# A change to a kernel

A Trainium2 kernel in raw Bass. Each change is traced through the code before it is run; then its result is given, and at the end why.

## The inputs

From the reference program:

~~~python
D_MODEL = 2048
BATCH = 1
SEQ = 256
DEPTH = 1
POOL_WINDOWS = (2, 4, 8, 16)
POOL_GROUPS = 4
POOL_GROUP_DIM = D_MODEL // 16
POOL_WIDTH = POOL_GROUPS * POOL_GROUP_DIM
GDN_HEAD_DIM = 128
GDN_HEADS = (3 * D_MODEL // 8) // GDN_HEAD_DIM
GDN_WIDTH = GDN_HEADS * GDN_HEAD_DIM
GDN_CONV = 4
GDN_CHUNK = 64
LRU_BLOCK_DIM = 128
LRU_WIDTH = D_MODEL - POOL_WIDTH - GDN_WIDTH
LRU_BLOCKS = LRU_WIDTH // LRU_BLOCK_DIM
LRU_CONV = 4
LRU_C = 8.0
IN_SIZES = (POOL_WIDTH, GDN_WIDTH, GDN_WIDTH, GDN_WIDTH, GDN_WIDTH, GDN_HEADS, GDN_HEADS, LRU_WIDTH, LRU_WIDTH)
IN_COLS = POOL_WIDTH + 4 * GDN_WIDTH + 2 * GDN_HEADS + 2 * LRU_WIDTH
D_FF = 3 * D_MODEL
FFN_CONV = 3
EPS = 1e-6
DEPTH_2 = 2
CHUNK = 64
Q_BLOCK = 128
N_BRANCH = 3
BRANCH_WIDTH = D_MODEL // 2
A_NOPE = 128
A_ROPE = 64
A_V = 128
A_HEADS = BRANCH_WIDTH // A_V
A_Q_RANK = D_MODEL // 4
A_KV_RANK = D_MODEL // 8
A_ROPE_THETA = 10000.0
B_DK = 64
B_DV = 128
B_HEADS = BRANCH_WIDTH // B_DV
B_ROT = B_DK // 4
def setup_inputs(seed=0):
    out = dict(first_inputs(seed))
    for name, value in second_inputs(seed + 1).items():
        if name != "x":
            out[name + "_2"] = value
    return out
def setup_inputs(seed=0):
    import zlib
    import numpy as np
    out = dict(_drawn_inputs(seed))
    spreads = {}
    factors = {'norm1_w': 3.225,
     'pool_b': 8.0,
     'gdn_norm_w': 5.776,
     'lru_conv_b': 2.809,
     'lru_ba': 8.0,
     'lru_bx': 8.0,
     'norm2_w': 3.378,
     'g_pre_2': 4.1,
     'a_g_cq_2': 8.0,
     'a_g_ckv_2': 8.0,
     'a_g_q_2': 8.0,
     'a_g_k_2': 8.0,
     'b_g_q_2': 8.0,
     'b_g_k_2': 8.0,
     'b_g_sub_2': 8.0,
     'c_g_q_2': 8.0,
     'c_g_k_2': 8.0,
     'c_rel_bias_2': 4.687}
    for name, (base, spread) in spreads.items():
        noise = np.random.default_rng([zlib.crc32(name.encode()), seed]).standard_normal(out[name].shape)
        drawn = base * np.exp(spread * noise) if base else spread * noise
        out[name] = jnp.asarray(drawn.astype(out[name].dtype))
    for name, factor in factors.items():
        out[name] = (out[name] * factor).astype(out[name].dtype)
    return out
~~~

## The kernel

This version passes the check below. Parts that the changes do not touch are left out, as marked.

~~~python
from contextlib import ExitStack
import concourse.bass as bass
import numpy as np
from concourse import mybir
F32 = mybir.dt.float32
F32R = mybir.dt.float32r
ALU = mybir.AluOpType
ACT = mybir.ActivationFunctionType
LN_EXP = "natural_log_exp_and_others"
GELU_TANH = "gelu_apprx_tanh_and_others"
SIGMOID = "sigmoid_and_others"
P = 128
SEQ = 256
# ... lines 14 to 30 left out
NH = 8
# ... lines 32 to 62 left out
def first_constants():
    t = np.arange(P)
    chunk = t // GC
    upto = ((t[:, None] <= t[None, :]) & (chunk[:, None] == chunk[None, :])).astype(np.float32)
    levels = []
    for b in (1, 2, 4, 8, 16, 32):
        pair = t // (2 * b)
        low = ((pair[:, None] == pair[None, :]) & ((t // b)[:, None] % 2 == 1) & ((t // b)[None, :] % 2 == 0))
        levels.append((low.T if b == 1 else low).astype(np.float32))
    return np.concatenate([upto] + levels, 1)
def shared_constants():
    t = np.arange(P)
    return np.concatenate([np.eye(P, dtype=np.float32), np.ones((P, P), np.float32),
                           (t[:, None] // 64 == t[None, :] // 64).astype(np.float32)], 1)
def pool_counts():
    pos = np.arange(SEQ)
    inv = np.stack([1.0 / np.minimum(pos + 1, w) for w in POOL_WINDOWS]).astype(np.float32)
    return np.ascontiguousarray(np.broadcast_to(inv[None], (P, 4, SEQ)))
def build_program(nc, t, out):
    with ExitStack() as ctx:
        S = Semaphores(nc)
# ... lines 84 to 103 left out
        bank = [ctx.enter_context(nc.psum_tensor(f"bank{i}", [P, 512], F32)) for i in range(2)]
# ... lines 105 to 157 left out
        def of(buf, base=0):
            return lambda k: (buf[:, base + k, 0:SEQ], buf[:, base + k, SEQ:2 * SEQ])
# ... lines 160 to 169 left out
        def square_tile(act, j, k, b, gain=None):
            at_least(act, "tile_acc", (KT - 1) * j + k - 1)
            act.activation(sqx[:, b % 2, 0:SEQ].unsqueeze(1), x[:, bass.ds(k, 1), :], ACT.Square).then_inc(S["tile_sq"], 1)
            if gain is not None:
                act.activation(sqx[:, b % 2, SEQ:2 * SEQ].unsqueeze(1), x[:, bass.ds(k, 1), :], ACT.Square, scale=gain).then_inc(S["tile_sq2"], 1)
# ... lines 175 to 207 left out
def first_block(nc, t, ctx, S, g):
# ... lines 209 to 212 left out
    bank, m, shared, mixed = g["bank"], g["m"], g["shared"], g["mixed"]
# ... lines 214 to 217 left out
    with ExitStack() as scope:
        def buf(name, cols, dtype=F32):
            return sb(name, cols, dtype, scope)
# ... lines 221 to 240 left out
        rs = buf("rs", [2, SEQ])
# ... lines 242 to 265 left out
        la, lt, lh = sig[:, 2:4, :], sq, rs
# ... lines 267 to 270 left out
        pd, py = sig, pre
# ... lines 272 to 341 left out
        def _(act):
# ... lines 343 to 415 left out
            def norm_factor(j):
                act.wait_ge(S["qk_ss"], j + 1)
                act.activation(rs[:, :, :], m[0][:, :].rearrange("p (k s) -> p k s", k=2), ACT.Ln,
                               bias=eps[:, 0:1]).then_inc(S["qk_ln"], 1)
                act.wait_ge(S["qk_ln"], j + 1)
                act.activation(rs[:, :, :], rs[:, :, :], ACT.Exp, scale=-0.5).then_inc(S["qk_rs"], 1)
# ... lines 422 to 424 left out
            def mix(j, side, more=True):
# ... lines 426 to 430 left out
                for k, (src, col) in enumerate(((0, egd), (0, bexpg), (2, beta))):
# ... lines 432 to 450 left out
                act.activation(mixed[:, bass.ds(MIX_GDN + j, 1), 0:SEQ], oy[:, :].unsqueeze(1), ACT.Copy).then_inc(S["mix_hi"], 1)
# ... lines 452 to 566 left out
            def ffn_third(third, last):
                n0 = B_FFN + third * FFN_BODIES
                with act.Fori(0, 8) as i:
                    n = n0 + i
                    for s in range(2):
                        pair = third * 16 + 2 * i + s
                        split_hi(act, n, 2 * s + 1)
                        act.wait_ge(S["ff_u"], pair + 1)
                        act.wait_ge(S[f"ff_prod{s}"], third * 8 + i)
                        act.activation(fg[:, s, :], pre[:, s, :], ACT.Copy,
                                       scale=vec("ffn_conv", 3 * pair + 2)).then_inc(S["ftap0"], 1)
                        act.wait_ge(S["fconv"], 2 * pair + 2)
# ... lines 579 to 585 left out
                        act.activation(mixed[:, bass.ds(2 * i + s, 1), 0:SEQ], fp[:, s, :].unsqueeze(1),
# ... lines 587 to 600 left out
        def _(dve):
# ... lines 602 to 721 left out
            def qk_normed(j):
                dve.wait_ge(S["qk_rs"], j + 1)
                dve.scalar_tensor_tensor(q_t[:, :], pre[:, 0, :], float(P) ** -0.5, rs[:, 0, :], ALU.mult, ALU.mult).then_inc(S["q_normed"], 1)
                dve.tensor_tensor(k_t[:, :], pre[:, 1, :], rs[:, 1, :], ALU.mult).then_inc(S["k_normed"], 1)
            def mix(j, side, more=True):
# ... lines 727 to 734 left out
                dve.tensor_tensor(dd[:, 1, :, :], dec2, upto.unsqueeze(1).broadcast_to([P, 2, P]), ALU.mult).then_inc(S["decm"], 1)
# ... lines 736 to 744 left out
                dve.tensor_tensor(xm[:, :, :], aa[:, 0, :, :], level[0].unsqueeze(1).broadcast_to([P, 2, P]),
                                  ALU.mult).then_inc(S["a1"], 1)
                dve.wait_ge(S["a1"], j + 1)
                dve.tensor_tensor(tu[:, 1, :, :], ident.unsqueeze(1).broadcast_to([P, 2, P]), xm[:, :, :],
# ... lines 749 to 753 left out
                for lev in range(5):
                    k = 5 * j + lev
                    dve.wait_ge(S["lx"], k + 1)
                    dve.tensor_tensor(xm[:, :, :], m[0][:, 0:SEQ].rearrange("p (k s) -> p k s", k=2),
                                      level[1 + lev].unsqueeze(1).broadcast_to([P, 2, P]), ALU.mult).then_inc(S["xm"], 1)
# ... lines 759 to 788 left out
                dve.tensor_tensor(mixed[:, bass.ds(MIX_GDN + j, 1), SEQ:2 * SEQ], oy[:, :].unsqueeze(1),
# ... lines 790 to 950 left out
            def way_out(n, first):
                for b in range(4):
# ... lines 953 to 956 left out
                    dve.tensor_tensor(x[:, ft, :], x[:, ft, :], bank[b % 2][:, 0:SEQ].unsqueeze(1), ALU.add).then_inc(S[f"x_add{b % 2}"], 1)
# ... lines 958 to 965 left out
            def ffn_third(third, last):
                n0 = B_FFN + third * FFN_BODIES
                with dve.Fori(0, 8) as i:
                    n = n0 + i
                    for s in range(2):
                        pair = third * 16 + 2 * i + s
                        split_lo(dve, n, 2 * s + 1)
                        dve.wait_ge(S["unit_done"], 4 * n + 2 * s + 1)
                        dve.wait_ge(S["fconv"], 2 * pair)
                        scaled(dve, pre[:, s, :], bank[0]).then_inc(S["ff_u"], 1)
                        dve.wait_ge(S["ftap0"], pair + 1)
                        for d in (1, 2):
                            if d > 1:
                                dve.wait_ge(S["fconv"], 2 * pair + d - 1)
                            dve.scalar_tensor_tensor(fg[:, s, d:], pre[:, s, 0:SEQ - d], vec("ffn_conv", 3 * pair + 2 - d),
# ... lines 981 to 988 left out
                        dve.wait_ge(S["ff_v"], pair + 1)
                        dve.wait_ge(S["ff_gelu"], pair + 1)
# ... lines 991 to 994 left out
                        dve.tensor_tensor(mixed[:, ft, SEQ:2 * SEQ], fp[:, s, :].unsqueeze(1), mixed[:, ft, 0:SEQ].bitcast(F32),
                                          ALU.subtract).then_inc(S["ff_lo"], 1)
                with dve.Fori(0, 4) as i:
                    n = n0 + 8 + i
                    for b in range(4):
# ... lines 1000 to 1002 left out
                        dve.tensor_tensor(x[:, ft, :], x[:, ft, :], bank[b % 2][:, 0:SEQ].unsqueeze(1), ALU.add).then_inc(S[f"x_add{b % 2}"], 1)
# ... lines 1004 to 1010 left out
        def _(pe):
# ... lines 1012 to 1199 left out
            def ffn_third(third, last):
                n0 = B_FFN + third * FFN_BODIES
                with pe.Fori(0, 8) as i:
                    n = n0 + i
                    for s in range(2):
                        pair = third * 16 + 2 * i + s
                        at_least(pe, "ff_u", pair)
# ... lines 1207 to 1209 left out
                        pe.wait_ge(S["ff_v"], pair)
# ... lines 1211 to 1222 left out
                        if first and b < 2:
                            up_done(third, b)
                        unit(pe, n0 + 8 + i, b, of(mixed), [(bank[b % 2][:, 0:SEQ], 0, KT, True, True)],
                             products(third) if first and b == 0 else None)
                down(0, True)
                with pe.Fori(1, 4) as i:
                    down(i, False)
            with pe.Fori(0, THIRDS - 1) as third:
                ffn_third(third, False)
            ffn_third(THIRDS - 1, True)
L_PRE, L_A, L_B, L_C, L_OUT, L_BODIES = 0, 2, 6, 22, 46, 50
L_COMB = (14, 30, 38)
F_PRE, F_A, F_COMB_A, F_B, F_COMB_B, F_C, F_COMB_C, F_OUT, F_ALL = 0, 6, 14, 30, 62, 78, 110, 126, 142
HALF, UQ = 8 * P, 12 * P
CQ, CKV, AKR = 0, 4, 6
LAT = 8
LATENT = ((0, 4), (4, 2), (6, 1))
A_SCALE, B_SCALE, C_SCALE = 192.0 ** -0.5, 64.0 ** -0.5, 128.0 ** -0.5
# ... lines 1241 to 1269 stand in the diff
        g[k] for k in ("load_unit", "split_hi", "split_lo", "split_lo_part", "unit", "unit_tiles", "of"))
    x, h, ident, ones, ones64, eps = (g[k] for k in ("x", "h", "ident", "ones", "ones64", "eps"))
    bank, m, sqx, tn, rn, mid = (g[k] for k in ("bank", "m", "sqx", "tn", "rn", "mixed"))
    gained_hi, gained_lo, scaled, normed, square_tile, add_squares, sum_squares, factor_act = (
        g[k] for k in ("gained_hi", "gained_lo", "scaled", "normed", "square_tile", "add_squares", "sum_squares",
                       "factor_act"))
    with ExitStack() as scope:
# ... lines 1277 to 1285 stand in the diff
        lam = buf("lam_t", 8)
        pre = buf("pre2", [9, SEQ])
        sig = buf("sig2", [2, SEQ])
        qk = buf("qk", [4, SEQ])
        kr = buf("kr", SEQ)
        sc = buf("sc", [2, 3 * P])
        p_t = buf("p_t", 3 * P)
        v_tok = buf("v_tok", [2, SEQ])
        zs = buf("zs2", [2, SEQ])
        bias_t = buf("bias_t", 3 * P)
        stat = buf("stat", [4, 4])
        sgy = buf("sgy", [4, SEQ])
        sg, yt = sgy[:, 0:2, :], sgy[:, 2:4, :]
        sq, rs = sqx[:, 0, :].rearrange("p (k s) -> p k s", k=2), sqx[:, 1, :].rearrange("p (k s) -> p k s", k=2)
        rope = tn[:, 0, :].rearrange("p (k s) -> p k s", k=2)
        osq, ors = tn[:, 1, 0:SEQ], tn[:, 1, SEQ:2 * SEQ]
        oy = buf("oy2", SEQ)
        lat_rs = sgy[:, 0:3, :]
        r1 = buf("r1", SEQ)[:, :]
# ... lines 1305 to 1318 left out
        def base(l):
# ... lines 1320 to 1328 left out
        def walk(eng, l, pair_body, head_body, comb_body, latents, pair_hooks, pair_tail, head_hooks, head_tail, table):
# ... lines 1330 to 1339 left out
            head_body(l, BR_B, 0, later_pair(pairs))
            def second(k):
                head_hooks(l, BR_B, 0, k)
                pair_tail(l, pairs - 1, k)
            head_body(l, BR_B, 1, second)
# ... lines 1345 to 1358 left out
            with eng.Fori(2, NH) as i:
                head_body(l, BR_B, i, later_head(BR_B, i))
            for i in range(4):
                comb_body(l, BR_A, i, last_head(BR_B, i))
            table(SIGMOID)
            with eng.Fori(4, 8) as i:
                comb_body(l, BR_A, i, no_hooks)
            table(LN_EXP)
# ... lines 1367 to 1370 left out
            for i in range(4):
                comb_body(l, BR_B, i, last_head(BR_C, i))
            table(SIGMOID)
            with eng.Fori(4, 8) as i:
                comb_body(l, BR_B, i, no_hooks)
# ... lines 1376 to 1383 left out
        def _(sp):
            sp.dma_start(v2[:, :], t["v2"]).then_inc(S["v2_in"], 16)
            sp.dma_start(lam0[:, :, :], t["lam0"]).then_inc(S["lam0_in"], 16)
            for l in range(NL):
                n = base(l)
                for b in range(4):
# ... lines 1390 to 1393 left out
                    if l == 0 and b == 1:
                        sp.dma_start(const[:, :], t["const2"]).then_inc(S["const2_in"], 16)
# ... lines 1396 to 1400 left out
                for l_head, f_head, br, f_comb in ((L_B, F_B, BR_A, F_COMB_A), (L_C, F_C, BR_B, F_COMB_B), (None, None, BR_C, F_COMB_C)):
# ... lines 1402 to 1415 left out
            for i, (a, b) in enumerate(OUT_PARTS):
# ... lines 1417 to 1422 left out
        def _(pool):
            pool.memset(qk[:, 0:2, :], 0.0).then_inc(S["qk_zero"], 1)
# ... lines 1425 to 1432 left out
            for l in range(NL):
# ... lines 1434 to 1451 left out
                with pool.Fori(0, NH) as i:
                    gated(head_no(l, BR_B, i), 0, head_no(l, BR_B, i))
                with pool.Fori(0, NH) as i:
# ... lines 1455 to 1457 left out
                    pool.tensor_tensor(bias_t[:, :], bias_t[:, :], mask, ALU.add).then_inc(S["bias_ok"], 1)
# ... lines 1459 to 1462 left out
        def _(act):
# ... lines 1464 to 1481 left out
            def norm(br, T, B=None):
                act.wait_ge(S["h_ss"], T + 1)
                act.wait_ge(S["qk_n"], 2 * T)
                if br == BR_B:
                    act.wait_ge(S["b_rope"], 3 * B)
                act.activation(rs, m[0][:, :].rearrange("p (k s) -> p k s", k=2), ACT.Ln, bias=eps[:, 0:1],
                               scale=1.0 / (64 if br == BR_B else P)).then_inc(S["h_ln"], 1)
                act.wait_ge(S["h_ln"], T + 1)
                act.activation(rs, rs, ACT.Exp, scale=-0.5).then_inc(S["h_rs"], 1)
# ... lines 1491 to 1494 left out
            def exponentials(br, T, B):
                for c in range(2 if br == BR_B else 1):
                    act.wait_ge(S[f"neg_max{c}"], (B if c else T) + 1)
                    for k, (a, b) in enumerate(((0, P), (P, 3 * P))):
                        act.activation(sc[:, c, a:b], sc[:, c, a:b], ACT.Exp, bias=stat[:, 0, 2 * c + k:2 * c + k + 1],
                                       accum_out=stat[:, 1, 2 * c + k:2 * c + k + 1]).then_inc(S[f"prob{c}"], 1)
# ... lines 1501 to 1514 left out
            def out_hi(T, slot):
                act.wait_ge(S["o_gated"], T + 1)
                act.activation(mid[:, slot, 0:SEQ], oy[:, :].unsqueeze(1), ACT.Copy).then_inc(S["hi_out"], 1)
            def pair_hooks(l, j, k):
                T, pair = head_no(l, BR_A, 2 * j), l * (NH // 2) + j
                if k == 0:
                    norm(BR_A, T)
                    for b in range(2):
                        act.wait_ge(S[f"bank{b}"], 2 * (base(l) - N_FIRST) + 2 * (L_A + j) + 2)
# ... lines 1524 to 1548 left out
            def head_tail(l, br, j, k):
# ... lines 1550 to 1552 left out
                elif k == 1 and br == BR_B:
                    out_squares(T, B)
                elif k == 2 and br == BR_B:
# ... lines 1556 to 1558 left out
            def pair_body(l, i, hooks):
                n, pair = base(l) + L_A + i, l * (NH // 2) + i
                T = head_no(l, BR_A, 2 * i)
                for b in range(4):
                    split_hi(act, n + (b + 1) // 4, (b + 1) % 4, {1: UQ, 2: HALF}.get(b, UNIT))
                    hooks(b)
                    if b == 3:
                        act.wait_ge(S["qr_ss"], pair + 1)
                        act.activation(ors, m[1][:, SEQ:2 * SEQ], ACT.Ln, bias=eps[:, 0:1], scale=1.0 / 64).then_inc(S["qr_ln"], 1)
                        act.wait_ge(S["qr_ln"], pair + 1)
# ... lines 1569 to 1573 left out
                    if b == 2:
                        act.wait_ge(S["qk_n"], 2 * T)
# ... lines 1576 to 1585 left out
            def head_body(l, br, i, hooks):
                n, T = base(l) + (L_B, L_C)[br - 1] + i, head_no(l, br, i)
# ... lines 1588 to 1603 left out
            def comb_body(l, br, i, hooks, split_y=False):
                n = base(l) + L_COMB[br] + i
# ... lines 1606 to 1619 left out
            for l in range(NL):
                n0 = base(l)
# ... lines 1622 to 1628 left out
                def latent_factor(part):
                    src, width = ((m[0][:, 0:SEQ], 4 * P), (m[0][:, SEQ:2 * SEQ], 2 * P), (m[1][:, 0:SEQ], 64))[part]
                    act.wait_ge(S["lat_ss"], 3 * l + part + 1)
                    act.activation(lat_rs[:, part, :], src, ACT.Ln, bias=eps[:, 0:1], scale=1.0 / width).then_inc(S["lat_ln"], 1)
                    act.wait_ge(S["lat_ln"], 3 * l + part + 1)
                    act.activation(lat_rs[:, part, :], lat_rs[:, part, :], ACT.Exp, scale=-0.5).then_inc(S["lat_rs"], 1)
                def latent_hi(part):
                    at, n = LATENT[part]
                    act.wait_ge(S["lat_n"], 7 * l + at + n)
# ... lines 1638 to 1680 left out
                    factor_act(act, 2 * l + 9, l + 2, rn[:, :])
        @block.vector
        def _(dve):
            def final_factor():
                dve.wait_ge(S["norm_r"], 6)
                dve.scalar_tensor_tensor(rn[:, :], m[0][:, SEQ:2 * SEQ], 1.0 / D, r1, ALU.mult, ALU.mult).then_inc(S["final_ms"], 1)
                dve.wait_ge(S["final_ms"], 1)
                dve.tensor_tensor(rn[:, :], rn[:, :], r1, ALU.mult).then_inc(S["final_ms"], 1)
                dve.wait_ge(S["norm_r"], 8)
                dve.tensor_tensor(rn[:, :], rn[:, :], r1, ALU.mult).then_inc(S["norm_r"], 1)
            def z_one(T, e):
                dve.wait_ge(S["z_e"], T + 1)
                dve.tensor_scalar(sig[:, e, :], sig[:, e, :], 1e18, 1.0, ALU.min, ALU.add).then_inc(S["z_1p"], 1)
            def norm(l, br, T, B, e):
                dve.wait_ge(S["h_rs"], T + 1)
                dve.wait_ge(S["score0"], T)
                gk = vec(l, ("ak_n", "bk", "ck_h")[br])
                gi = (0, 2, 3)[br]
                q_dst, k_dst = (rope[:, 0, :], rope[:, 1, :]) if br == BR_B else (qk[:, 3, :], qk[:, 2, :])
# ... lines 1700 to 1710 stand in the diff
                for k, r in enumerate((slice(0, 64), slice(64, P))):
                    dve.tensor_tensor(qk[r, k, :], rope[r, 0, :], rs[r, 0, :], ALU.add).then_inc(S["b_rope"], 1)
                dve.tensor_tensor(qk[:, 2, :], rope[:, 1, :], rs[:, 1, :], ALU.add).then_inc(S["b_rope"], 1)
            def maxima(br, T, B):
                dve.wait_ge(S["p_tr"], T)
                for c in range(2 if br == BR_B else 1):
                    cnt = B if c else T
                    dve.wait_ge(S[f"score{c}"], cnt + 1)
                    if br == BR_C:
                        dve.wait_ge(S["bias_ok"], B + 1)
                    msk = bias_t if br == BR_C else mask
                    dve.memset(stat[:, 3, c:c + 1], 0.0)
                    for k, (a, b) in enumerate(((0, P), (P, 3 * P))):
                        ins = dve.tensor_tensor_reduce(sc[:, c, a:b], m[3 + c][:, a:b], msk[:, a:b], 1.0, -3.0e38, ALU.add,
                                                       ALU.max, stat[:, 2, 2 * c + k:2 * c + k + 1])
                        ins.then_inc(S[f"max{c}"], 1)
                    dve.wait_ge(S[f"max{c}"], 2 * cnt + 2)
                    dve.tensor_scalar(stat[:, 0, 2 * c:2 * c + 2], stat[:, 2, 2 * c:2 * c + 2], -1.0, None, ALU.mult).then_inc(S[f"neg_max{c}"], 1)
            def divide(br, T, B):
                dve.wait_ge(S["prob0"], 2 * T + 2)
                if br == BR_B:
                    dve.wait_ge(S["prob1"], 2 * B + 2)
                nstat = 4 if br == BR_B else 2
                dve.reciprocal(stat[:, 2, 0:nstat], stat[:, 1, 0:nstat]).then_inc(S["recip"], 1)
                dve.wait_ge(S["recip"], T + 1)
                if br == BR_B:
                    dve.tensor_scalar(stat[:, 2, 2:4], stat[:, 2, 2:4], lam[:, 4:5], None, ALU.mult).then_inc(S["b_lam"], 1)
                    dve.wait_ge(S["b_lam"], B + 1)
                for k, (a, b) in enumerate(((0, P), (P, 3 * P))):
                    dve.tensor_scalar(sc[:, 0, a:b], sc[:, 0, a:b], stat[:, 2, k:k + 1], None, ALU.mult).then_inc(S["p_norm"], 1)
                if br == BR_B:
                    dve.wait_ge(S["p_norm"], 2 * T + 2)
                    for k, (a, b) in enumerate(((0, P), (P, 3 * P))):
                        dve.scalar_tensor_tensor(sc[:, 0, a:b], sc[:, 1, a:b], stat[:, 2, 2 + k:3 + k], sc[:, 0, a:b],
                                                 ALU.mult, ALU.add).then_inc(S["b_diff"], 1)
            def gate_out(br, T, B, e):
                dve.wait_ge(S["o_mm"], T + 1)
                dve.wait_ge(S["lo_out"], T)
                dve.wait_ge(S["hi_out"], T)
                if br == BR_B:
                    dve.wait_ge(S["b_rs"], B + 1)
                    dve.scalar_tensor_tensor(oy[:, :], m[2][:, 0:SEQ], gq[:, 4:5], ors, ALU.mult, ALU.mult).then_inc(S["b_on"], 1)
                    dve.wait_ge(S["b_on"], B + 1)
                dve.wait_ge(S["z_silu"], T + 1)
                dve.tensor_tensor(oy[:, :], oy[:, :] if br == BR_B else m[2][:, 0:SEQ], zs[:, e, :], ALU.mult).then_inc(S["o_gated"], 1)
            def out_lo(T, slot):
                dve.wait_ge(S["hi_out"], T + 1)
                dve.wait_ge(S["o_gated"], T + 1)
# ... lines 1759 to 1767 stand in the diff
                    dve.tensor_tensor(qk[r, k, :], rope[r, 0, :], rope[r, 1, :], ALU.add).then_inc(S["qr_rope"], 1)
            def pair_hooks(l, j, k):
                T, pair = head_no(l, BR_A, 2 * j), l * (NH // 2) + j
                if k == 0:
                    norm(l, BR_A, T, None, 0)
                    pair_rope(pair)
                elif k == 1:
                    norm(l, BR_A, T + 1, None, 1)
                    maxima(BR_A, T, None)
                    divide(BR_A, T, None)
                elif k == 2:
                    maxima(BR_A, T + 1, None)
                    divide(BR_A, T + 1, None)
                else:
                    gate_out(BR_A, T, None, 0)
            def pair_tail(l, j, k):
                T = head_no(l, BR_A, 2 * j)
                if k == 0:
# ... lines 1786 to 1789 left out
            def head_hooks(l, br, j, k):
# ... lines 1791 to 1794 left out
                elif k == 1:
                    if br == BR_B:
# ... lines 1797 to 1807 left out
            def pair_body(l, i, hooks):
                n, pair = base(l) + L_A + i, l * (NH // 2) + i
                for b in range(4):
# ... lines 1811 to 1819 left out
                    elif b == 3:
                        dve.wait_ge(S["qr_rs"], pair + 1)
                        dve.wait_ge(S["qr_pre"], pair + 1)
                        dve.scalar_tensor_tensor(rope[:, 0, :], pre[:, 2, :], gq[:, 1:2], ors, ALU.mult, ALU.mult).then_inc(S["qr_n"], 1)
# ... lines 1824 to 1826 left out
            def head_body(l, br, i, hooks):
                n, T = base(l) + (L_B, L_C)[br - 1] + i, head_no(l, br, i)
                for b in range(4):
                    split_lo(dve, n + (b + 1) // 4, (b + 1) % 4)
                    hooks(b)
                    if b < 2:
                        first_b = br == BR_B and isinstance(i, int) and i == 0 and b == 0
                        dve.wait_ge(S["qk_n"], 2 * T - 2 if first_b else 2 * T)
# ... lines 1835 to 1839 left out
            def comb_body(l, br, i, hooks, split_y=False):
                n = base(l) + L_COMB[br] + i
                for b in range(4):
# ... lines 1843 to 1855 left out
                    if br == BR_A:
                        dve.tensor_tensor(y[:, j, :], sg[:, s, :].unsqueeze(1), bank[1][:, 0:SEQ].unsqueeze(1), ALU.mult).then_inc(S["bank1"], 1)
                    else:
                        dve.tensor_tensor(yt[:, s, :], sg[:, s, :], bank[1][:, 0:SEQ], ALU.mult).then_inc(S["bank1"], 1)
                        dve.wait_ge(S["bank1"], 2 * (n - N_FIRST) + s + 1)
                        dve.tensor_tensor(y[:, j, :], y[:, j, :], yt[:, s, :].unsqueeze(1), ALU.add).then_inc(S["y_done"], 1)
# ... lines 1862 to 1867 left out
            for l in range(NL):
                n0 = base(l)
                def gains():
                    dve.wait_ge(S["v2_in"], 16)
                    dve.wait_ge(S["lam0_in"], 16)
                    for k, (name, scale) in enumerate((("aq_n", A_SCALE), ("aq_r", A_SCALE), ("bq", B_SCALE), ("cq_h", C_SCALE))):
# ... lines 1874 to 1883 left out
                def latent_normed(part):
# ... lines 1885 to 1887 left out
                    for k in range(n):
                        dve.scalar_tensor_tensor(y[:, 8 + at + k, :], y[:, at + k, :], gains_of[:, k:k + 1], lat_rs[:, part, :],
                                                 ALU.mult, ALU.mult).then_inc(S["lat_n"], 1)
                def latent_lo(part):
# ... lines 1892 to 1894 left out
                    dve.wait_ge(S["lat_n"], 7 * l + at + n)
# ... lines 1896 to 1906 left out
                    elif b == 5:
                        lambdas()
                    if b < 4:
                        evict(dve, n, b % 4, y[:, b, :])
                    elif b < 6:
                        dve.wait_ge(S["unit_done"], 4 * n + b - 4 + 1)
                        scaled(dve, y[:, b, :], bank[b % 2]).then_inc(S[f"bank{b % 2}"], 2)
                    elif b == 6:
                        latent_normed(0)
                    else:
                        dve.wait_ge(S["unit_done"], 4 * n + 4)
                        scaled(dve, y[:, 6, :], m[3]).then_inc(S["kr_raw"], 1)
                def latents(k):
                    if k == 0:
                        latent_lo(0)
                        latent_normed(1)
                    elif k == 1:
                        latent_lo(1)
                        latent_normed(2)
# ... lines 1926 to 1933 stand in the diff
                walk(dve, l, pair_body, head_body, comb_body, latents, pair_hooks, pair_tail, head_hooks, head_tail, no_hooks)
                split_lo(dve, n0 + L_OUT, 1)
                for c in range(2):
                    dve.wait_ge(S["y_hi"], 6 * l + c + 5)
                    dve.tensor_tensor(mid[:, 4 * c:4 * c + 4, SEQ:2 * SEQ], y[:, 8 + 4 * c:12 + 4 * c, :],
                                      mid[:, 4 * c:4 * c + 4, 0:SEQ].bitcast(F32), ALU.subtract).then_inc(S["y_lo"], 1)
                def way_out(i, first):
                    n = n0 + L_OUT + i
                    for b in range(4):
                        if not first or b == 3:
                            split_lo(dve, n + (b + 1) // 4, (b + 1) % 4)
                        dve.wait_ge(S["unit_done"], 4 * n + b + 1)
                        ft = bass.ds(4 * i + b, 1)
                        dve.tensor_tensor(x[:, ft, :], x[:, ft, :], bank[b % 2][:, 0:SEQ].unsqueeze(1), ALU.add).then_inc(S[f"bank{b % 2}"], 1)
                        if first and b < 2:
                            split_lo(dve, n, b + 2)
                        if l + 1 < NL:
                            dve.wait_ge(S[f"bank{b % 2}"], 2 * (l * L_BODIES + L_OUT + i) + b // 2 + 1)
                            gained_lo(dve, l + 3, 4 * i + b, gain(l + 1, 4 * i + b))
# ... lines 1953 to 1958 left out
        def _(pe):
# ... lines 1960 to 1967 left out
            def score(br, T, B, e):
                pe.wait_ge(S["max0"], 2 * T)
                if br == BR_B:
                    pe.wait_ge(S["max1"], 2 * B)
                    pe.wait_ge(S["b_rope"], 3 * B + 3)
                else:
                    pe.wait_ge(S["qk_n"], 2 * T + 2)
                for c in range(2 if br == BR_B else 1):
                    q = qk[:, c if br == BR_B else 3, :]
                    for k, (a, b) in enumerate(((0, P), (P, 3 * P))):
# ... lines 1978 to 1988 left out
            def transpose_p(br, T, B):
                if br == BR_B:
                    pe.wait_ge(S["b_diff"], 2 * B + 2)
                else:
                    pe.wait_ge(S["p_norm"], 2 * T + 2)
                pe.wait_ge(S["p_t"], T)
                for k in range(3):
                    mm = pe.transpose(m[5][:, k * P:(k + 1) * P], sc[:, 0, k * P:(k + 1) * P], ident)
                mm.then_inc(S["p_tr"], 1)
            def product(T, V, e):
                pe.wait_ge(S["p_t"], T + 1)
                pe.wait_ge(S["v_tok"], V + 1)
                pe.wait_ge(S["o_gated"], T)
                v0, v1 = v_tok[:, e, 0:P], v_tok[:, e, P:2 * P]
                pe.matmul(m[2][:, P:2 * P], v1, p_t[:, 2 * P:3 * P], start=True, stop=False)
                pe.matmul(m[2][:, P:2 * P], v0, p_t[:, P:2 * P], start=False, stop=True)
                pe.matmul(m[2][:, 0:P], v0, p_t[:, 0:P], start=True, stop=True).then_inc(S["o_mm"], 1)
            def pair_hooks(l, j, k):
# ... lines 2007 to 2014 stand in the diff
                    transpose_v(v_no(l, BR_A, j), 2, m[4])
                    pe.wait_ge(S["kr"], l + 1)
                    pe.wait_ge(S["qr_rope"], 2 * pair + 2)
                    score(BR_A, T, None, 0)
                elif k == 2:
                    score(BR_A, T + 1, None, 1)
                    transpose_p(BR_A, T, None)
                else:
                    transpose_p(BR_A, T + 1, None)
                    product(T, v_no(l, BR_A, j), 0)
            def pair_tail(l, j, k):
                if k == 0:
                    product(head_no(l, BR_A, 2 * j + 1), v_no(l, BR_A, j), 1)
            def head_hooks(l, br, j, k):
                T, B = head_no(l, br, j), b_no(l, j)
# ... lines 2030 to 2039 stand in the diff
                    score(br, T, B, 0)
            def head_tail(l, br, j, k):
                T, B = head_no(l, br, j), b_no(l, j)
                if k == 0:
                    transpose_p(br, T, B)
                elif k == 1:
                    product(T, v_no(l, br, j), 0)
                elif k == 2 and br == BR_B:
                    pe.wait_ge(S["b_sq"], B + 1)
                    pe.matmul(m[1][:, 0:SEQ], ones, osq, start=True, stop=True).then_inc(S["b_ss"], 1)
            def pair_body(l, i, hooks):
                n, pair = base(l) + L_A + i, l * (NH // 2) + i
                for b in range(4):
                    hooks(b)
                    if b == 3:
                        pe.wait_ge(S["qr_sq"], pair + 1)
                        pe.matmul(m[1][:, SEQ:2 * SEQ], ones64, osq, start=True, stop=True).then_inc(S["qr_ss"], 1)
                        pe.wait_ge(S["v_tok"], v_no(l, BR_A, i))
                    free(n, b)
# ... lines 2059 to 2064 stand in the diff
                    else:
                        pe.wait_ge(S["lat_lo"], 2 * l + 2)
                        unit(pe, n, 3, lat(CKV, 2), [(bank[1][:, 0:SEQ], 0, 2, True, True), (bank[1][:, SEQ:2 * SEQ], 2, 2, True, True),
                                                     (m[4][:, 0:SEQ], 4, 2, True, True), (m[4][:, SEQ:2 * SEQ], 6, 2, True, True)])
            def head_body(l, br, i, hooks):
                n = base(l) + (L_B, L_C)[br - 1] + i
                for b in range(4):
                    hooks(b)
                    free(n, b)
                    unit(pe, n, b, of(h), [(bank[b % 2][:, 0:SEQ], 0, KT, True, True)])
            def comb_body(l, br, i, hooks, split_y=False):
                n = base(l) + L_COMB[br] + i
                for b in range(4):
                    hooks(b)
                    free(n, b)
                    if b % 2 == 0:
                        unit(pe, n, b, of(h), [(bank[0][:, 0:SEQ], 0, KT, True, True)])
                        continue
                    if b == 1:
                        pe.wait_ge(S["lo_out"], head_no(l, br, NH))
                    unit(pe, n, b, of(mid, SLOT[br]), [(bank[1][:, 0:SEQ], 0, 8, True, True)])
            for l in range(NL):
                n0 = base(l)
                def latent_sum(part):
                    if part < 2:
                        at_least(pe, "lat_ln", 3 * l + part)
# ... lines 2091 to 2094 left out
                        pe.wait_ge(S["lat_sq"], 7 * l + 7)
                        pe.wait_ge(S["lam_e"], l + 1)
                        pe.matmul(m[1][:, 0:SEQ], ones64, y[:, 14, :], start=True, stop=True).then_inc(S["lat_ss"], 1)
                for b in range(8):
                    n, bb = n0 + b // 4, b % 4
                    if b == 3:
                        pe.wait_ge(S["lam_p"], l + 1)
                        pe.matmul(m[1][:, 0:2], ones64, lam[:, 0:2], start=True, stop=True).then_inc(S["lam_ss"], 1)
                    if b == 6:
                        latent_sum(0)
                        at_least(pe, "max0", 2 * head_no(l, BR_A, 0))
                        unit(pe, n, bb, of(h), [(m[3][:, 0:SEQ], 0, 8, True, False)])
                    elif b == 7:
                        unit(pe, n, bb, of(h, 8), [(m[3][:, 0:SEQ], 0, 8, False, True)])
                    else:
                        free(n, bb)
                        unit(pe, n, bb, of(h), [(bank[bb % 2][:, 0:SEQ], 0, KT, True, True)], normed(pe, l + 2) if b == 0 else None)
                def latents(k):
                    if k == 0:
# ... lines 2114 to 2123 stand in the diff
                    return mid[:, k, 0:SEQ], mid[:, k, SEQ:2 * SEQ]
                def way_out(i, b0):
                    n = n0 + L_OUT + i
                    for b in range(b0, 4):
                        free(n, b)
                        unit(pe, n, b, split_parts, [(bank[b % 2][:, 0:SEQ], 0, KT, True, True)])
                n = n0 + L_OUT
                for b in range(2):
                    free(n, b)
                    pe.wait_ge(S["y_lo"], 6 * l + 4)
                    unit_tiles(pe, n, b, split_parts, bank[b][:, 0:SEQ], 0, 8)
                for b in range(2):
                    for k, lo in ((8, 5), (12, 6)):
                        pe.wait_ge(S["y_lo"], 6 * l + lo)
                        unit_tiles(pe, n, b, split_parts, bank[b][:, 0:SEQ], k, k + 4)
                way_out(0, 2)
                with pe.Fori(1, 4) as i:
                    way_out(i, 0)
                if l + 1 < NL:
                    sum_squares(pe, l + 2)
OUTER = ((1, SEQ, D), "float32")
# ... lines 2145 to 2149 left out
def first_layout(i):
    w_in = i["w_in"][0]
    cat = np.concatenate
# ... lines 2153 to 2158 left out
    def in_pairs(a, b):
        us = [units(w).reshape(LB // 2, 2, P, UNIT) for w in (a, b)]
        return cat(us, 1).reshape(-1, P, UNIT)
# ... lines 2162 to 2166 left out
    w1 = cat([interleave(q, k, v, z), units(pool), in_pairs(xr, gr), units(i["w_out"][0])] + ffn)
# ... lines 2168 to 2170 left out
    def tokens(v):
        return np.broadcast_to(cat([v, v])[None], (P, 2 * GH))
    v1 = cat([rows(i["norm1_w"][0], KT), rows(i["norm2_w"][0], KT), rows(i["final_norm_w"], KT), conv,
              rows(i["gdn_norm_w"][0], 1), lconv, rows(i["lru_conv_b"][0], LB), rows(i["lru_ba"][0], LB),
              rows(i["lru_bx"][0], LB), rows(i["lru_lambda"][0], LB), i["pool_b"][0].T,
              rows(i["pool_scale"][0], 4), fconv, tokens(i["gdn_dt_bias"][0]), tokens(i["gdn_a_log"][0]),
              rows(i["g_pre_2"][0], KT)], 1)
    gw = np.stack([i["lru_wa"][0], i["lru_wx"][0]], 1)
    gw = gw.reshape(LB // 2, 2, 2, P, P).transpose(0, 3, 1, 2, 4)
    return {"x": i["x"][0].T.reshape(KT, P, SEQ).transpose(1, 0, 2), "w1": w1, "v1": v1,
            "w_ab": np.pad(cat([a, bt], 1).reshape(KT, P, 2 * GH).transpose(1, 0, 2).reshape(P, -1),
                           ((0, 0), (0, AB_COLS - KT * 2 * GH))), "gw": gw,
            "pool_w": i["pool_w"][0].transpose(1, 0, 2), "masks": first_constants(),
            "shared": shared_constants(), "pool_counts": pool_counts()}
def layer_layout(i):
    cat = np.concatenate
    full, kr, uq, ukv, br, v2, bias = [], [], [], [], [], [rows(i["final_norm_w"], KT)], []
    cuts = np.cumsum([0, 512, 256, 64] + [1024] * 5 + [1024] * 4 + [3 * D])
    for l in range(NL):
        w = i["w_in_2"][l]
        cq, ckv, k_r, az, bq, bk, bv, bz, cqh, ck, cv, cz, gate = [w[:, a:b] for a, b in zip(cuts[:-1], cuts[1:])]
        def heads(*ws):
            return np.stack([units(a) for a in ws], 1).reshape(-1, P, UNIT)
# ... lines 2194 to 2203 stand in the diff
        br.append(cat([units(i["w_branch_2"][l, n]) for n in range(3)]))
        def col(v):
# ... lines 2206 to 2212 stand in the diff
               cat([i["b_lam_2"][l].T] * 2, 0)]
        rel = i["c_rel_bias_2"][l]
        q, k = np.arange(P)[:, None], np.arange(SEQ)[None]
        near, last = GC - 1, rel.shape[1] - 1
        bias.append(cat([rel[:, np.clip(q - k[:, 0:P] + near, 0, last)], rel[:, np.clip(P + q - k + near, 0, last)]], 2))
    start = np.array([[0.8 - 0.6 * np.exp(-0.3 * l), 1.0 - (0.8 - 0.6 * np.exp(-0.3 * l))] for l in range(NL)], np.float32)
    return {"w2": np.stack(full), "w_kr": np.stack(kr), "w_uq": np.stack(uq), "w_ukv": np.stack(ukv),
            "w_br": np.stack(br), "v2": cat(v2, 1), "bias": cat(bias),
            "lam0": np.broadcast_to(start[None], (P, NL, 2)), "const2": layer_constants()}
def kernel(**inputs):
    import concourse.bacc as bacc
    from concourse.bass_utils import run_bass_kernel_spmd
    i = {k: np.asarray(v) for k, v in inputs.items()}
    nc = bacc.Bacc("TRN2", target_bir_lowering=False, num_devices=1, dynamic_dma_scratch_size=8192)
    arrays, t = {}, {}
    for name, a in {**first_layout(i), **layer_layout(i)}.items():
        arrays[f"in_{name}"] = a = np.ascontiguousarray(a)
        t[name] = nc.dram_tensor(f"in_{name}", a.shape, F32, kind="ExternalInput").ap()
    out = nc.dram_tensor("out_x", (P, KT, SEQ), F32, kind="ExternalOutput").ap()
# ... lines 2232 to 2235 left out
~~~

## The check

Each version is built for the chip and then run in the instruction-level simulator with its race detector on. The run must end, and the outputs must be finite and agree with the reference within bounds. A version can fail by a data race, a semaphore race, a deadlock, NaN or inf, wrong values, a read of memory that it has not written, or a refusal by the build. The simulator fills memory that was never written with NaN and refuses most reads of bytes that still belong to an earlier tile.

## Change 1, to the kernel above

~~~diff
--- before.py
+++ after.py
@@ -1241,29 +1241,25 @@
 BR_A, BR_B, BR_C = 0, 1, 2
 SLOT = (0, 8, 0)
 V2_AT = KT
+A_ORDER = (*range(0, 16), *range(32, 48), *range(16, 32), *range(48, 64))
+A_PARTNERS = [*range(16, 32), *range(0, 16)]
+B_PARTNERS = [*range(8, 16), *range(0, 8), *range(16, 32)]
 OUT_PARTS = ((0, 4), (4, 8), (8, 12), (12, 14), (14, 15), (15, 16))
 def layer_constants():
-    def rot(period, half):
-        r = np.zeros((P, P), np.float32)
-        for base in range(0, P, period):
-            for k in range(half):
-                r[base + half + k, base + k] = -1.0
-                r[base + k, base + half + k] = 1.0
-        return r
-    def table(dim, theta, period):
+    def table(dim, theta, order):
         f = np.float32
         inv = f(1.0) / (f(theta) ** (np.arange(0, dim, 2, dtype=f) / f(dim)))
         ang = np.arange(SEQ, dtype=f)[None, :] * inv[:, None].astype(f)
         cos, sin = np.ones((P, SEQ), f), np.zeros((P, SEQ), f)
-        for base in range(0, P, period):
-            for k in range(dim):
-                cos[base + k] = np.cos(ang[k % (dim // 2)])
-                sin[base + k] = np.sin(ang[k % (dim // 2)])
+        for base in range(0, P, 64):
+            for row, k in enumerate(order):
+                cos[base + row] = np.cos(ang[k % (dim // 2)])
+                sin[base + row] = np.sin(ang[k % (dim // 2)]) * (-1.0 if k < dim // 2 else 1.0)
         return cos, sin
     q = np.arange(P)[:, None] // GC
     mask = np.concatenate([np.where(np.arange(P)[None] // GC <= q, 0.0, NEG),
                            np.where(np.arange(SEQ)[None] // GC <= q + 2, 0.0, NEG)], 1).astype(np.float32)
-    return np.concatenate([rot(64, 32), rot(64, 8), mask, *table(64, 10000.0, 64), *table(16, 500000.0, 64)], 1)
+    return np.concatenate([mask, *table(64, 10000.0, A_ORDER), *table(16, 500000.0, range(16))], 1)
 def hybrid_layers(nc, t, out, ctx, S, g):
     sb, at_least = g["sb"], g["at_least"]
     load_unit, split_hi, split_lo, split_lo_part, unit, unit_tiles, of = (
@@ -1277,9 +1273,9 @@
         def buf(name, cols, dtype=F32):
             return sb(name, cols, dtype, scope)
         y = buf("y", [KT, SEQ])
-        const = buf("const2", 2 * P + 3 * P + 4 * SEQ)
-        rot_a, rot_b, mask = const[:, 0:P], const[:, P:2 * P], const[:, 2 * P:5 * P]
-        cos_a, sin_a, cos_b, sin_b = (const[:, 5 * P + k * SEQ:5 * P + (k + 1) * SEQ] for k in range(4))
+        const = buf("const2", 3 * P + 4 * SEQ)
+        mask = const[:, 0:3 * P]
+        cos_a, sin_a, cos_b, sin_b = (const[:, 3 * P + k * SEQ:3 * P + (k + 1) * SEQ] for k in range(4))
         v2 = buf("v2", KT + NL * V2_COLS)
         lam0 = buf("lam0", [NL, 2])
         gq = buf("gq", 8)
@@ -1700,11 +1696,12 @@
                 dve.scalar_tensor_tensor(q_dst, pre[:, e, :], gq[:, gi:gi + 1], rs[:, 0, :], ALU.mult, ALU.mult).then_inc(S["qk_n"], 1)
                 dve.scalar_tensor_tensor(k_dst, pre[:, 3 + e, :], gk, rs[:, 1, :], ALU.mult, ALU.mult).then_inc(S["qk_n"], 1)
             def rotate(T, B):
-                dve.wait_ge(S["b_rot"], B + 1)
                 dve.wait_ge(S["score1"], B)
                 dve.wait_ge(S["qk_n"], 2 * T + 2)
-                dve.tensor_tensor(rs, m[1][:, :].rearrange("p (k s) -> p k s", k=2),
-                                  sin_b.unsqueeze(1).broadcast_to([P, 2, SEQ]), ALU.mult).then_inc(S["b_sin"], 1)
+                dve.memset(stat[:, 3, 2:3], 0.0)
+                dve.stream_shuffle(rs, rope, B_PARTNERS).then_inc(S["b_rot"], 1)
+                dve.wait_ge(S["b_rot"], B + 1)
+                dve.tensor_tensor(rs, rs, sin_b.unsqueeze(1).broadcast_to([P, 2, SEQ]), ALU.mult).then_inc(S["b_sin"], 1)
                 dve.tensor_tensor(rope, rope, cos_b.unsqueeze(1).broadcast_to([P, 2, SEQ]), ALU.mult).then_inc(S["b_cos"], 1)
                 dve.wait_ge(S["b_sin"], B + 1)
                 dve.wait_ge(S["b_cos"], B + 1)
@@ -1759,9 +1756,12 @@
                 dve.tensor_tensor(mid[:, slot, SEQ:2 * SEQ], oy[:, :].unsqueeze(1), mid[:, slot, 0:SEQ].bitcast(F32),
                                   ALU.subtract).then_inc(S["lo_out"], 1)
             def pair_rope(pair):
+                dve.wait_ge(S["qk_zero"], 1)
+                dve.wait_ge(S["qr_n"], pair + 1)
+                dve.memset(stat[:, 3, 2:3], 0.0)
+                dve.stream_shuffle(rope[:, 1, :], rope[:, 0, :], A_PARTNERS).then_inc(S["qr_rot"], 1)
                 dve.wait_ge(S["qr_rot"], pair + 1)
-                dve.wait_ge(S["qk_zero"], 1)
-                dve.tensor_tensor(rope[:, 1, :], m[1][:, 0:SEQ], sin_a, ALU.mult).then_inc(S["qr_s"], 1)
+                dve.tensor_tensor(rope[:, 1, :], rope[:, 1, :], sin_a, ALU.mult).then_inc(S["qr_s"], 1)
                 dve.tensor_tensor(rope[:, 0, :], rope[:, 0, :], cos_a, ALU.mult).then_inc(S["qr_s"], 1)
                 dve.wait_ge(S["qr_s"], 2 * pair + 2)
                 for k, r in enumerate((slice(0, 64), slice(64, P))):
@@ -1926,8 +1926,9 @@
                     elif k == 2:
                         dve.wait_ge(S["const2_in"], 16)
                         dve.wait_ge(S["lat_n"], 7 * l + 7)
+                        dve.stream_shuffle(y[:, 15, :], y[:, 14, :], A_PARTNERS).then_inc(S["kr_rot"], 1)
                         dve.wait_ge(S["kr_rot"], l + 1)
-                        dve.tensor_tensor(y[:, 15, :], m[5][:, 0:SEQ], sin_a, ALU.mult).then_inc(S["kr_s"], 1)
+                        dve.tensor_tensor(y[:, 15, :], y[:, 15, :], sin_a, ALU.mult).then_inc(S["kr_s"], 1)
                         dve.tensor_tensor(y[:, 14, :], y[:, 14, :], cos_a, ALU.mult).then_inc(S["kr_s"], 1)
                         dve.wait_ge(S["kr_s"], 2 * l + 2)
                         dve.tensor_tensor(kr[:, :], y[:, 14, :], y[:, 15, :], ALU.add).then_inc(S["kr"], 1)
@@ -2007,8 +2008,6 @@
                 T, pair = head_no(l, BR_A, 2 * j), l * (NH // 2) + j
                 if k == 0:
                     norm(T)
-                    pe.wait_ge(S["qr_n"], pair + 1)
-                    pe.matmul(m[1][:, 0:SEQ], rot_a, rope[:, 0, :], start=True, stop=True).then_inc(S["qr_rot"], 1)
                 elif k == 1:
                     norm(T + 1)
                     pe.wait_ge(S["bank1"], 2 * (base(l) - N_FIRST) + 2 * (L_A + j) + 2)
@@ -2030,10 +2029,6 @@
                 if k == 0:
                     pe.wait_ge(S["v_tok"], v_no(l, br, j))
                     norm(T, ones if br == BR_C else ones64)
-                elif k == 1:
-                    if br == BR_B:
-                        pe.wait_ge(S["qk_n"], 2 * T + 2)
-                        pe.matmul(m[1][:, :], rot_b, rope.rearrange("p k s -> p (k s)"), start=True, stop=True).then_inc(S["b_rot"], 1)
                 elif k == 2:
                     pe.wait_ge(S["h_ln"], T + 1)
                     transpose_v(v_no(l, br, j), 1, m[0])
@@ -2059,6 +2054,7 @@
                     if b < 2:
                         unit(pe, n, b, of(h), [(bank[b][:, 0:SEQ], 0, KT, True, True)])
                     elif b == 2:
+                        pe.wait_ge(S["lat_ln"], 3 * l + 3)
                         pe.wait_ge(S["lat_lo"], 2 * l + 1)
                         unit(pe, n, 2, lat(CQ, 4), [(bank[0][:, 0:SEQ], 0, 4, True, True), (bank[0][:, SEQ:2 * SEQ], 4, 4, True, True),
                                                     (m[1][:, 0:SEQ], 8, 4, True, True)])
@@ -2114,10 +2110,6 @@
                         latent_sum(1)
                     elif k == 1:
                         latent_sum(2)
-                    elif k == 2:
-                        pe.wait_ge(S["lat_n"], 7 * l + 7)
-                        pe.wait_ge(S["const2_in"], 16)
-                        pe.matmul(m[5][:, 0:SEQ], rot_a, y[:, 14, :], start=True, stop=True).then_inc(S["kr_rot"], 1)
                 walk(pe, l, pair_body, head_body, comb_body, latents, pair_hooks, pair_tail, head_hooks, head_tail, no_hooks)
                 def split_parts(k):
                     k = (k + 8) % KT
@@ -2194,10 +2186,12 @@
         gates = units(gate)
         full.append(cat([units(cq), units(ckv), units(az), gates[0:KT], heads(bq, bk, bv, bz), gates[KT:2 * KT],
                          heads(cqh, ck, cv, cz), gates[2 * KT:], units(i["w_out_2"][l])]))
+        k_r = k_r[:, A_ORDER]
         twice = cat([k_r, k_r], 1)
         kr.append(np.stack([units(twice[0:D // 2])[0], units(twice[D // 2:])[0]]))
         u = i["a_w_uq_2"][l].reshape(512, NH // 2, 2, 192)
-        u = cat([u[:, :, 0, 0:P], u[:, :, 1, 0:P], u[:, :, 0, P:], u[:, :, 1, P:]], 2)
+        rope_cols = [P + k for k in A_ORDER]
+        u = cat([u[:, :, 0, 0:P], u[:, :, 1, 0:P], u[:, :, 0, rope_cols], u[:, :, 1, rope_cols]], 2)
         uq.append(u.reshape(4, P, NH // 2, 3, P).transpose(2, 1, 3, 0, 4).reshape(NH // 2, P, -1))
         u = i["a_w_ukv_2"][l].reshape(256, NH // 2, 2, 2, P).transpose(0, 1, 3, 2, 4)
         ukv.append(u.reshape(2, P, NH // 2, 4, P).transpose(2, 1, 3, 0, 4).reshape(NH // 2, P, -1))
@@ -2206,7 +2200,7 @@
             return v.reshape(P, 1)
         def twin(v):
             return cat([v, v]).reshape(P, 1)
-        aq, ak = i["a_g_q_2"][l], i["a_g_k_2"][l]
+        aq, ak = (i[name][l][[*range(P), *rope_cols]] for name in ("a_g_q_2", "a_g_k_2"))
         v2 += [rows(i["g_pre_2"][l], KT), rows(i["a_g_cq_2"][l], 4), rows(i["a_g_ckv_2"][l], 2), col(aq[0:P]),
                twin(aq[P:]), col(ak[0:P]), twin(ak[P:]), twin(i["b_g_q_2"][l]), twin(i["b_g_k_2"][l]),
                col(i["b_g_sub_2"][l]), col(i["c_g_q_2"][l]), col(i["c_g_k_2"][l]),
~~~

### Trace

1. The hunks, in order.
 - Constants: adds `A_ORDER`, `A_PARTNERS`, `B_PARTNERS`; `rot` and its two matrices go; sin tables carry the sign; rows follow `order`.
 - `const`: shrinks by 2P columns, with `mask` and the tables re-sliced.
 - `rotate`: `stream_shuffle(rs, rope, B_PARTNERS)` replaces the product in `m[1]`; `b_rot` now rises on DVE; a memset of `stat[:, 3, 2:3]` is added.
 - `pair_rope`: shuffles `rope[:, 0]` to `rope[:, 1]`, `qr_rot` on DVE, same memset.
 - DVE latents k=2: shuffles `y[:, 14]` to `y[:, 15]`, `kr_rot` on DVE.
 - PE: three rotation matmuls and their waits on `qr_n`, `qk_n`, `lat_n`, `const2_in` go; a wait on `lat_ln` enters `pair_body` b=2.
 - Layout: rope columns and gains of q and k are permuted.

2. Does the permutation compute the same rotation? `A_ORDER` puts dims 0..15 in rows 0..15, 32..47 in rows 16..31, 16..31 in rows 32..47, 48..63 in rows 48..63. The partner of dim k is k±32, so row 0 (dim 0) pairs with row 16 (dim 32), row 31 (dim 47) with row 15 (dim 15), row 40 (dim 24) with row 56 (dim 56). Each pair stays in one 32-row quadrant, and `A_PARTNERS` swaps its halves. It is an involution, so the mask's direction does not matter. The old matrix had `r[base + half + k, base + k] = -1.0`: output k takes -x[k+half]. The new sin is negative for `k < dim // 2`, the same sign.

3. For B, `range(16)` pairs 0 with 8; `B_PARTNERS` swaps 0..7 with 8..15 and keeps 16..31. Rows 32..63 are shuffled too, but sin is 0 and cos 1 there, so 0 times a finite value is added. Rows 64 on repeat the head. The values agree.

4. Do weights and gains follow? `k_r[:, A_ORDER]` is a slice plus a sequence: 64 columns, duplicated by `twice`. `u[:, :, 0, rope_cols]` has adjacent advanced indices on axes 2 and 3, giving (512, 4, 64), and the concatenation stays 128+128+64+64 = 384 = 3P. `rope_cols` is set before `aq, ak`, and its gains have 128+64 entries in the same order. Both sides of the dot product are permuted alike, and `ones64` sums ignore order.

5. Constant size: the array has 384+4·256 = 1408 columns; `buf("const2", 3 * P + 4 * SEQ)` is 1408. Slices start at 384 and end at 1408. No printed PE line still names `rot_a` or `rot_b`, so PE no longer needs `const2_in`.

6. Operand legality: the Trainium skill's VectorE page lists STREAM_SHUFFLE with a 1× program for fp32 SBUF, and says the reshape block has a 32-way permute mode. Masks have 32 entries; all operands cover 128 partitions; the shapes are [P,2,256] to the same and [P,256] to the same. The memset column 2 of `stat[:, 3]` exists in `[4, 4]`, and `maxima` uses only columns 0 and 1.

7. Does the shuffle read finished data? `pair_rope` waits `qr_n >= pair + 1`, the increment on the write of `rope[:, 0]`. `rotate` waits `qk_n >= 2T + 2`, covering both rope halves and also the reads of `rs` by those two instructions, so overwriting `rs` is ordered. Latents waits `lat_n >= 7l + 7`. Each product then waits on the shuffle's own count (pair+1, B+1, l+1) before reading, and the in-place cos product follows that wait. The VectorE page's stale same-engine read is thereby avoided.

8. Lost order towards DVE: `qr_rot` from PE used to imply that earlier scores had finished reading `qk`. Can `qk[r, k, :]` now be overwritten early? `pair_rope(pair)` follows `norm(l, BR_A, T, None, 0)`, which has `dve.wait_ge(S["score0"], T)`. For pair 1, T=2, so two scores are complete. In `rotate`, the same norm wait plus `score1 >= B` stays. For the first B head after eight A heads, score0 >= 8. The increment's exact matmul is in left-out lines 1978 to 1988. The zeroed halves are guarded by `qk_zero`, moved earlier.

9. Lost order towards PE in pairs: the removed `qr_n` wait protected `m[1]`. Its next writers are the b=2 unit and the b=3 `ones64` matmul. Pair 1: `hooks(1)` holds `pe.wait_ge(S["qr_rope"], 2 * pair + 2)` with pair 0, so 2; that follows `qr_n` 1, which followed `qr_pre` and `qr_rs`, so the readers of both halves are finished before b=2. For the last pair the same hook runs in head 0 of B, before any b_ss matmul.

10. Pair 0: the removed `lat_n` wait in PE latents k=2 had ordered ACT's Ln on `m[1][:, 0:SEQ]` (part 2) before the b=2 unit writes `m[1]`. The new `lat_ln >= 3l + 3` replaces it: 3 for l=0, 6 for l=1. The same wait covers ACT's reads of `m[0]` in parts 0 and 1 before pair 1's norm. Can it hang? `latent_sum(2)` is issued in `hooks(1)`, before the wait, and the old `lat_n` of 7 required the same Ln; the new wait is weaker.

11. B heads: with the m[1] rotation gone, is `b_ss` of head B+1 safe against ACT reading b_ss of B? `product(T)` on PE waits `o_gated >= T`, whose previous gate waited `b_rs >= B + 1`, hence after that Ln. It precedes the next b_ss on PE. The removed `qk_n` wait guarded `rope` for the matmul only; `score` still waits `b_rope >= 3B + 3`.

12. `transpose_v` into `m[4]` at k=1 also came after the removed `qr_n` wait. The `bank1` wait remains directly in that hook; the rest of its guards are left out.

13. Layer 1 overwrites `y[:, 15]` after DVE waited `y_hi >= 6l + c + 5` in layer 0 (6 at c=1), so ACT's reads are over. `y[:, 14]` has lost its PE rotation reader; the sum matmul before it is covered by `lat_rs`.

14. No fault emerges. The riskiest new accesses are the writes of `qk` without PE's `qr_rot`, closed by the `score0` wait in `norm`, and the b=2 write of `m[1]`, closed by the new `lat_ln` wait. Remaining risk lies in the unseen guards of `transpose_v` and in builder rules for the shuffle. The forecast is a pass.

Verdict before the run: it passes the check (chance of passing: 84 in 100).

### Result

The version passed the check.

## Why change 1 passed

A near version failed with a data race:

~~~text
PsumBankConflict: PSUM bank conflict (core 0): PE WRITE(m1) and the earlier Activation READ(m1) both use PSUM bank 3, partitions 0-31, and nothing orders them: the earlier instruction is Activation instruction #941 and engine PE is only synchronized with Activation instructions through #939.
Prior Instruction I-7771 : ACT Activation wait:S[lat_ss]>=3 out=[dt.float32@sgy_set+512:[[1024, 128], [1, 256]]] in=[dt.float32@m1_set:[[512, 128], [1, 256]], dt.float32@eps_set:[[1, 128], [1, 1]], 0.015625, 0] func=ActivationFunctionType.Ln  update:S[lat_ln]++1
[cut]
~~~

From that version to this one:

~~~diff
--- before.py
+++ after.py
@@ -2055,4 +2055,5 @@
                         unit(pe, n, b, of(h), [(bank[b][:, 0:SEQ], 0, KT, True, True)])
                     elif b == 2:
+                        pe.wait_ge(S["lat_ln"], 3 * l + 3)
                         pe.wait_ge(S["lat_lo"], 2 * l + 1)
                         unit(pe, n, 2, lat(CQ, 4), [(bank[0][:, 0:SEQ], 0, 4, True, True), (bank[0][:, SEQ:2 * SEQ], 4, 4, True, True),
~~~

The easiest place to break was the first pair of a layer on `m[1]`. ACT's part-2 Ln reads `(m[1][:, 0:SEQ], 64)` and raises `lat_ln`; soon after, PE's b=2 unit writes `(m[1][:, 0:SEQ], 8, 4, True, True)`.

Before the change, PE's latents k=2 stage waited `pe.wait_ge(S["lat_n"], 7 * l + 7)` for its rotation matmul. That count comes after the part-2 factor, so it also ordered the Ln before the bank write. Moving the rotation to the DVE shuffle removed the wait. The remaining `lat_lo >= 2 * l + 1` covers part 0 only.

The added `pe.wait_ge(S["lat_ln"], 3 * l + 3)` restores the order: 3 for l=0, 6 for l=1. The increment sits on the Ln itself, so the read is over when PE passes.

The near version differs by this line alone. Its message names PE WRITE(m1) against Activation #941, I-7771, with `wait:S[lat_ss]>=3`, scale 0.015625 (1/64) and `S[lat_ln]++1`: layer 0's part-2 Ln. PE was synchronized only through #939. The PE instruction is cut from the message; it is likely the b=2 unit.

The deciding rule is the message's: two engines on one PSUM bank and quadrant need an order. The Trainium skill's PSUM page says the same.

On a chip. No chip run of this version is shown, and a pass in the simulator leaves that open.

The trace in hindsight. The forecast was right. Step 10 decided it: it tied the lost `lat_n` wait to ACT's Ln on `m[1]` and named the new `lat_ln` wait as its replacement, which the near version's run confirms.

Step 3 is false in "Rows 64 on repeat the head": the table repeats every 64 rows, but rows 64 to 127 feed `qk[r, 1, :]`, the query of the second score. The values still agree.

The result settles, for the simulator, the doubts about the shuffle's acceptance by the build and the guards of `transpose_v`. Steps 8, 9, 12 and 13 leaned partly on left-out lines, and step 10's hook order on the unprinted part of `walk`.

To carry over. When a matmul moves off PE, check what its removed waits also ordered: here the `lat_n` wait kept PE's next write of `m[1]` behind ACT's Ln, and a wait on that Ln's own increment took over.
